# A change to a kernel

A Trainium2 kernel in raw Bass. Each change is traced through the code before it is run; then its result is given, and at the end why.

## The inputs

From the reference program:

~~~python
D_MODEL = 1024
BATCH = 1
SEQ = 512
DEPTH = 2
N_MIXERS = 2
SB_HEADS = 16
SB_HEAD_DIM = D_MODEL // SB_HEADS
Q_BLOCK = 128
HG_EXPAND = 128
HG_HEADS = D_MODEL // HG_EXPAND
HG_KEY_DIM = HG_EXPAND
HG_VAL_DIM = D_MODEL // HG_HEADS
HG_CHUNK = 64
D_FF = 4 * D_MODEL
N_SB = (DEPTH + N_MIXERS - 1) // N_MIXERS
N_HG = DEPTH // N_MIXERS
EPS = 1e-6
CHUNK = 64
CONV_K = 4
GLA_HEADS = 4
GLA_DK = 64
GLA_DV = 128
GLA_QK = GLA_HEADS * GLA_DK
GLA_WIDTH = GLA_HEADS * GLA_DV
GLA_GATE_RANK = 16
GLA_GATE_TEMP = 16.0
DIFF_HEADS = 4
DIFF_DH = 64
DIFF_DV = 2 * DIFF_DH
DIFF_QK = DIFF_HEADS * 2 * DIFF_DH
DIFF_WIDTH = DIFF_HEADS * DIFF_DV
MIX_WIDTH = GLA_WIDTH + DIFF_WIDTH
GLA_CONV_WIDTH = 2 * GLA_QK + GLA_WIDTH
SPLIT_SIZES = (GLA_QK, GLA_QK, GLA_WIDTH, GLA_GATE_RANK, GLA_WIDTH,
               DIFF_QK, DIFF_QK, DIFF_WIDTH, DIFF_WIDTH)
IN_WIDTH = 2 * GLA_QK + 2 * GLA_WIDTH + GLA_GATE_RANK + 2 * DIFF_QK + 2 * DIFF_WIDTH
_drawn_inputs = setup_inputs
def setup_inputs(seed=0):
    out = dict(first_inputs(seed))
    for name, value in second_inputs(seed + 1).items():
        if name != "x":
            out[name + "_2"] = value
    return out
def setup_inputs(seed=0):
    import zlib
    import numpy as np
    out = dict(_drawn_inputs(seed))
    spreads = {}
    factors = {'norm_gains': 2.988,
     'sb_q_gain': 8.0,
     'sb_k_gain': 8.0,
     'hg_norm_gain': 8.0,
     'b_ada_2': 3.701,
     'norm_g_2': 8.0,
     'w_gk_2': 3.286,
     'b_gk_2': 8.0,
     'gla_norm_g_2': 8.0,
     'qn_g_2': 8.0,
     'kn_g_2': 8.0,
     'lam_q1_2': 8.0,
     'lam_k1_2': 8.0,
     'lam_q2_2': 6.952,
     'lam_k2_2': 8.0,
     'diff_norm_g_2': 8.0}
    for name, (base, spread) in spreads.items():
        noise = np.random.default_rng([zlib.crc32(name.encode()), seed]).standard_normal(out[name].shape)
        drawn = base * np.exp(spread * noise) if base else spread * noise
        out[name] = __import__('jax').numpy.asarray(drawn.astype(out[name].dtype))
    for name, factor in factors.items():
        out[name] = (out[name] * factor).astype(out[name].dtype)
    return out
~~~

## The kernel

This version passes the check below. Parts that the changes do not touch are left out, as marked.

~~~python
import math
from contextlib import ExitStack
import numpy as np
import concourse.bass as bass
from concourse import mybir
P = 128
SEQ = 512
D_MODEL = 1024
KT = D_MODEL // P
ST = SEQ // P
D_FF = 4 * D_MODEL
FH = D_FF // 2 // P
# ... lines 13 to 15 left out
DH = 64
PAIRS = D_MODEL // P
HG_HEADS = D_MODEL // P
CHUNK = 64
NCH = SEQ // CHUNK
DIFF_HEADS = 4
GLA_PAIRS = 2
# ... lines 23 to 32 left out
T_ATT_O = T_ATT + 3 * PAIRS
# ... lines 34 to 37 left out
T_B2 = T_MLP1 + 2 * (FH + 2 * KT)
B2_TILES = 1 + 6 * GLA_PAIRS + 4 * DIFF_HEADS + KT
T_END = T_B2 + 2 * B2_TILES
RAW = 4
# ... lines 42 to 50 left out
M_ONES, M_HEADS, M_ID, M_NEGTRI, M_NEGONE, M_MASK = range(6)
R_ID, R_NEGTRI, R_NEGONE, R_MASK = range(4)
# ... lines 53 to 57 left out
    for name, width in [("ng00", KT), ("ng01", KT), ("ng10", KT), ("ng11", KT), ("qg", 1), ("kg", 1), ("hgg", 1),
                        ("c", KT)]:
# ... lines 60 to 62 left out
        for name, width in [("norm_g", KT), ("b_ada", MOD_TILES), ("conv", 4 * KT), ("b_gk", 2), ("gla_g", 1),
                            ("qn", 1), ("kn", 1), ("diff_g", 1), ("lam", 4)]:
# ... lines 65 to 68 left out
class At:
    def __init__(self, rep, j=None, body=0):
        if isinstance(j, int):
            rep, j = rep + j * body, None
        self.rep, self.j, self.body = rep, j, body
    def __add__(self, k):
        return At(self.rep + k, self.j, self.body)
    def of(self, mul, add=0):
        v = self.rep * mul + add
        return v if self.j is None else self.j * (self.body * mul) + v
    @property
    def v(self):
        return self.of(1)
    def map(self, mul, add=0):
        return At(self.rep * mul + add, self.j, self.body * mul)
def build_program(nc, stream, ada_w, x_in, vecs_in, mats_in, lvmask_in, wgk_in, y_out, upto="all"):
    with ExitStack() as ctx:
# ... lines 86 to 111 left out
        scr2 = sb("scr2", [P, 16, SEQ], F32)
# ... lines 113 to 116 left out
        ps_g = [psum(f"ps_g{i}", [P, SEQ]) for i in range(2)]
        ps_z = [psum(f"ps_z{i}", [P, SEQ]) for i in range(3)]
# ... lines 119 to 126 left out
        tile_used = sem("tile_used")
        x_ready = sem("x_ready")
# ... lines 129 to 141 left out
        def ev(name):
            if name not in s:
                s[name] = sem(name)
            return s[name]
        def vec(name, k=0):
            return vecs[:, VC[name] + k:VC[name] + k + 1]
        def raw_slot(t):
            return t.rep % (RAW - 1) if t.rep < T_ATT_O else (t.rep - T_ATT_O) % RAW
        def raw_count(t):
            if t.rep < T_ATT_O:
                ring, before, n = RAW - 1, 0, t.rep
            else:
                ring, n = RAW, t.rep - T_ATT_O
                before = T_ATT_O // (RAW - 1) if raw_slot(t) < RAW - 1 else 0
            v = 16 * (before + n // ring + 1)
            return v if t.j is None else t.j * (16 * (t.body // ring)) + v
        def split_hi(act, t):
            act.wait_ge(raw_in[raw_slot(t)], raw_count(t))
            if t.rep >= 2:
                act.wait_ge(tile_used, t.of(1, -1))
            nc.scalar.activation(w_hi[:, t.rep % 2], raw[:, raw_slot(t)], ACT.Copy).then_inc(whi_ready, 1)
        def split_lo(pool, t):
            pool.wait_ge(whi_ready, t.of(1, 1))
            nc.gpsimd.tensor_tensor(w_lo[:, t.rep % 2], raw[:, raw_slot(t)], w_hi[:, t.rep % 2].bitcast(F32),
                                    ALU.subtract).then_inc(wlo_ready, 1)
        def gemm(pe, t, o, rhs, kts, first, last, waits=None, free=None):
            pe.wait_ge(wlo_ready, t.of(1, 1))
            if free:
                pe.wait_ge(*free)
            bank = ps_g[o % 2]
            for n, (k, kk) in enumerate(kts):
                if waits is not None:
                    waits(pe, k)
                hi, lo = rhs(k)
                for m, (w, r) in enumerate([(w_hi, hi), (w_hi, lo), (w_lo, hi)]):
                    ins = nc.tensor.matmul(bank[:], w[:, t.rep % 2, kk], r, start=(first and n == 0 and m == 0),
                                           stop=(last and n == len(kts) - 1 and m == 2))
            if kts[-1][1] == KT - 1:
                ins.then_inc(tile_used, 1)
        def h_rhs(k):
            return h_hi[:, k], h_lo[:, k]
        def a_rhs(k):
            return a_hi(k), a_lo(k)
        ALL = [(k, k) for k in range(KT)]
# ... lines 186 to 195 left out
        def norm_act(act, n, shift=None):
            act.wait_ge(nstat_ready, n + 1)
            act.activation(rstd_x, ps_s[:], ACT.Ln, bias=small[:, 0:1], scale=1.0 / D_MODEL).then_inc(nln_done, 1)
            act.wait_ge(nln_done, n + 1)
            act.activation(rstd_x, rstd_x, ACT.Exp, scale=-0.5).then_inc(nrstd_ready, 1)
            for k in range(KT):
                act.wait_ge(h_tmp, KT * n + k + 1)
                if shift is None:
                    act.activation(h_hi[:, k], tmp_x[k % 2], ACT.Copy).then_inc(hhi_ready, 1)
                else:
                    act.activation(h_hi[:, k], tmp_x[k % 2], ACT.Identity, bias=shift(k)).then_inc(hhi_ready, 1)
        def norm_dve(dve, n, gain, shift=None, tiles_before=0):
            dve.wait_ge(nrstd_ready, n + 1)
            nc.vector.memset(acc[:], 0.0).then_inc(acc_zero, 1)
            if tiles_before:
                dve.wait_ge(tile_used, tiles_before)
            for k in range(KT):
# ... lines 213 to 216 left out
                nc.vector.scalar_tensor_tensor(tmp_x[k % 2], x[:, k], gain(k), rstd_x, ALU.mult,
                                               ALU.mult).then_inc(h_tmp, 1)
# ... lines 219 to 221 left out
        def lo_part(dve, n, k, shift):
            dve.wait_ge(hhi_ready, KT * n + k + 1)
            hi = h_hi[:, k].bitcast(F32)
            if shift is None:
                nc.vector.tensor_tensor(h_lo[:, k], tmp_x[k % 2], hi, ALU.subtract).then_inc(h_ready, 1)
            else:
                nc.vector.scalar_tensor_tensor(h_lo[:, k], tmp_x[k % 2], shift(k), hi, ALU.add,
                                               ALU.subtract).then_inc(h_ready, 1)
# ... lines 230 to 238 stand in the diff
                nc.vector.scalar_tensor_tensor(xd, bank, gate(d), xd, ALU.mult, ALU.add).then_inc(x_ready, 1)
            if squares:
                sum_dve(dve, q)
        def sum_dve(dve, q):
            dve.wait_ge(xsq_ready, q.of(1, 1))
            dve.wait_ge(acc_ready, q.v)
            nc.vector.tensor_tensor(acc[:], acc[:], xsq[q.rep % 2], ALU.add).then_inc(acc_ready, 1)
        def square_act(act, d, r, q):
            act.wait_ge(x_ready, r.of(1, 1))
# ... lines 248 to 250 left out
        def prologue_act(act):
            c3 = small[:, 16:24]
            act.activation(c3, c3, ACT.Exp, scale=-1.0).then_inc(csil_act, 1)
            act.wait_ge(csil_act, 1)
            act.activation(c3, c3, ACT.Ln, bias=1.0).then_inc(csil_act, 1)
# ... lines 256 to 259 left out
        class Unit:
# ... lines 261 to 264 left out
            def act_square(self, act, n, src):
                if n.rep:
                    act.wait_ge(self.stat_ready, n.v)
                act.activation(self.sq, src, ACT.Square).then_inc(self.sq_ready, 1)
# ... lines 269 to 274 left out
            def act_rstd(self, act, n, used, k):
# ... lines 276 to 278 left out
                act.activation(self.rstd, ps_s[:], ACT.Ln, bias=small[:, 0:1],
                               scale=1.0 / self.width).then_inc(self.ln_done, 1)
                act.wait_ge(self.ln_done, n.of(1, 1))
                act.activation(self.rstd, self.rstd, ACT.Exp, scale=-0.5).then_inc(self.rstd_ready, 1)
        class Turn:
# ... lines 284 to 286 left out
            def pe(self, pe, n, src):
# ... lines 288 to 290 left out
                for i in range(ST):
                    ins = nc.tensor.transpose(ps_t[:, i * P:(i + 1) * P], src[:, i * P:(i + 1) * P],
# ... lines 293 to 297 left out
        class LogSig:
# ... lines 299 to 306 left out
            def act(self, act, n):
                act.wait_ge(self.abs_ready, n.of(1, 1))
                act.activation(self.buf, self.buf, ACT.Exp, scale=-1.0).then_inc(self.exp_done, 1)
                act.wait_ge(self.exp_done, n.of(1, 1))
                act.activation(self.buf, self.buf, ACT.Ln, bias=1.0).then_inc(self.ln_ready, 1)
            def dve_min(self, dve, n, src, dst):
                dve.wait_ge(self.ln_ready, n.of(1, 1))
                return nc.vector.scalar_tensor_tensor(dst, src, 0.0, self.buf, ALU.min,
                                                      ALU.subtract).then_inc(self.ready, 1)
# ... lines 316 to 332 left out
        def att_z(pe, a, h):
# ... lines 334 to 338 left out
            for i in (0, 1, 3, 2):
# ... lines 340 to 343 left out
                ins = nc.tensor.matmul(ps_z[c][:, col:col + P], mats_r[:, R_ID], mats_r[:, R_MASK], start=False,
# ... lines 345 to 347 left out
        def att_tri(pe, a, h):
            H = a.map(2, h)
            def add(i, j, last=False):
                (ci, coli), (cj, colj) = Z_AT[i], Z_AT[j]
                w, col = SEQ - P * j, coli + P * (j - i)
                for n, part in enumerate((sp_hi, sp_lo)):
                    ins = nc.tensor.matmul(ps_z[ci][:, col:col + w], mats_r[:, R_NEGTRI if i == j else R_NEGONE],
# ... lines 355 to 367 left out
        def att_pv(pe, a, h):
# ... lines 369 to 373 left out
            for i in range(ST):
                c, col = Z_AT[i]
                w = SEQ - P * i
                ins = nc.tensor.matmul(ps_o[:, P * i:SEQ], vtok[a.rep % 2][:, P * i:P * i + P],
# ... lines 378 to 500 left out
        def pipelined3(eng, step, n):
# ... lines 502 to 506 left out
            step(eng, At(n - 1), At(n - 2), At(n - 3))
            step(eng, None, At(n - 1), At(n - 2))
            step(eng, None, None, At(n - 1))
        def out_steps(eng, step, T, R, Q):
            for d in range(KT):
# ... lines 512 to 520 stand in the diff
        def out_act(act, T, R, Q, squares=True, last=False, begun=False):
            def step(t, d, r, q):
                if not (begun and d.rep == 0):
                    split_hi(act, t + 1)
                if squares:
# ... lines 526 to 532 stand in the diff
            def step(t, d, r, q):
                if not (begun and d.rep == 0):
# ... lines 535 to 541 stand in the diff
            out_steps(dve, lambda t, d, r, q: resid_dve(dve, t, d, r, q, gate, squares), T, R, Q)
        r_b = [scr[:, 8], scr[:, 9]]
        s_b = [scr[:, 10], scr[:, 11]]
        relu_done, asq_ready, ahi_ready, a_ready = ev("relu_done"), ev("asq_ready"), ev("ahi_ready"), ev("a_ready")
# ... lines 546 to 554 left out
        def before(u):
# ... lines 556 to 568 left out
        def modulation_dve(dve, i):
            slot = i.rep % ADA
            dve.wait_ge(ada_in[slot], (i.rep // ADA + 1) * 16 if i.j is None else i.j * 16 + (i.rep // ADA * 16 + 16))
# ... lines 572 to 639 left out
        def ffn_dve(dve, m, T, n, R, Q):
            for half in range(2):
                for quarter in (2 * half, 2 * half + 1):
                    hi, lo = (a_hi0, a_lo0) if quarter % 2 == 0 else (a_hi1, a_lo1)
                    for j in quarter_loop(dve, m, quarter):
                        for k in range(4):
# ... lines 646 to 650 left out
                            dve.wait_ge(a_ready, before(u))
                            nc.vector.tensor_tensor(s_b[k % 2], r_b[k % 2], r_b[k % 2],
                                                    ALU.mult).then_inc(asq_ready, 1)
                            dve.wait_ge(asq_ready, u.of(1, 1))
                            dve.wait_ge(ahi_ready, u.of(1, 1))
                            nc.vector.tensor_tensor(lo[:, at], s_b[k % 2], hi[:, at].bitcast(F32),
                                                    ALU.subtract).then_inc(a_ready, 1)
# ... lines 658 to 664 stand in the diff
            dve.wait_ge(mod_ready, 2 * m + 1)
            g = vecs[:, VC[f"norm_g{m}"]:VC[f"norm_g{m}"] + KT]
            nc.vector.scalar_tensor_tensor(mod[:, m, KT:2 * KT], mod[:, m, KT:2 * KT], 1.0, g, ALU.add,
                                           ALU.mult).then_inc(mod_ready, 1)
# ... lines 669 to 685 left out
        def hg_level_pe(pe, a, n):
# ... lines 687 to 700 left out
            for i in range(ST):
                ts = slice(P * i, P * i + P)
                ins = nc.tensor.matmul(ps_z[n % 3][:, ts], k[:, ts], q[:, ts], start=True, stop=True)
            ins.then_inc(hlev_ready, 1)
        def hg_inter_pe(pe, a):
            def part(bank, col, k, j):
# ... lines 707 to 717 left out
        def hg_pv_pe(pe, a):
# ... lines 719 to 722 left out
            for i in range(ST):
                for j in range(i, ST):
                    s = sd_b[:, P * i:P * i + P] if i == j else si_b[:, P * INTER[i, j]:P * INTER[i, j] + P]
                    ins = nc.tensor.matmul(ps_o[:, P * j:P * j + P], hv[a.rep % 2][:, P * i:P * i + P], s,
# ... lines 727 to 770 left out
        def hg_front_act(act, g, part):
# ... lines 772 to 784 left out
            else:
                n = g.map(3, part - 1)
                dst, done = (qq[par], hqe_ready) if part == 2 else (sg[par], hsg_ready)
# ... lines 788 to 822 left out
        def hg_front_dve(dve, g, part, stage=0):
# ... lines 824 to 830 left out
            bank = ps_g[(part) % 2][:]
# ... lines 832 to 943 left out
        def hg_pool(pool, g, a, b):
# ... lines 945 to 949 left out
            elif a: split_lo(pool, At(T_HG_O + 1))
            for i, l in enumerate([(2, 3), (4, 5), (6, 7)]):
                if a:
                    for k in l:
                        hg_d_pool(pool, a, k)
# ... lines 955 to 996 stand in the diff
        def swish_n(c, it, l):
            return l * len(SWISH) + SWISH.index((c, it)) + 1
        def item_n(it, l, per=1):
            return (l * (GLA_PAIRS if it[0] == "gla" else DIFF_HEADS) + it[1]) * per
        def parity(it):
            return ITEMS.index(it) % 2
        res = [[scr[:, 6 * i + k] for k in range(6)] for i in range(2)]
        cv_b, bls_b, gx_b, glr_b = [scr[:, 12], scr[:, 13]], scr[:, 14], scr[:, 15], scr[:, 16]
        gb_b = [scr2[:, 0], scr2[:, 1]]
        bsq_b, brstd_b, bot_b, bvT_b = (scr2[:, 2 + i] for i in range(4))
        dec_b, ktok_b, vtok_b = scr2[:, 6], scr2[:, 7], [scr2[:, 8], scr2[:, 9]]
        st_b = scr2[:, 10:12].rearrange("p a s -> p (a s)")
        at_b = scr2[:, 6:10]
# ... lines 1010 to 1015 stand in the diff
        gdec_ready, gdec_exp, gdec_end, gk_ready = ev("gdec_ready"), ev("gdec_exp"), ev("gdec_end"), ev("gk_ready")
        gu_ready, gs_ready, go_ready = ev("gu_ready"), ev("gs_ready"), ev("go_ready")
        ds_ready, dmask_ready, dmax_ready, dneg_ready, dexp_ready = (ev("ds_ready"), ev("dmask_ready"),
                                                                     ev("dmax_ready"), ev("dneg_ready"), ev("dexp_ready"))
# ... lines 1020 to 1022 left out
        bog_ready, bohi_ready, bolo_ready = ev("bog_ready"), ev("bohi_ready"), ev("bolo_ready")
        N_BACK = 2 * GLA_PAIRS + DIFF_HEADS
        def out_n(it, m, l):
            return l * N_BACK + (2 * it[1] + m if it[0] == "gla" else 2 * GLA_PAIRS + it[1])
        def reader(tile, l):
            if tile == 0:
                return glr_ready, l + 1
# ... lines 1030 to 1036 stand in the diff
                return bstd_used, nth(STATS, ("qk"[c], ("diff", h)), l).v + 1
            if c == 2:
                return dv_ready, item_n(("diff", h), l) + 1
            return bres_ready, swish_n(c, ("diff", h), l)
        def stat_src(name, it, l):
            t = T_B2 + l * B2_TILES + FIRST_TILE[it]
# ... lines 1043 to 1048 stand in the diff
                it = s[-1]
                if s[0] == "gemm":
                    tile, half = s[1], s[2]
                    gemm(pe, At(T + tile), T + tile, h_rhs, H2 if half else H1, not half, bool(half),
                         h_waits(4 + l) if tile == 0 else None,
                         reader(tile - 2, l) if tile >= 2 and not half else None)
                elif s[0] == "gate":
                    p = s[1]
# ... lines 1057 to 1062 stand in the diff
                    if n.v:
                        pe.wait_ge(b_unit.ln_done, n.v)
                    nc.tensor.matmul(ps_s[:], mats[:, stat_src(s[1], it, l)[1]], bsq_b, start=True,
                                     stop=True).then_inc(b_unit.stat_ready, 1)
                elif s[0] == "turn":
                    src = {"k": res[parity(it)][1], 0: res[parity(it)][2], 1: res[parity(it)][3], "v": bvT_b}[s[1]]
# ... lines 1069 to 1071 left out
                    elif s[1] in (0, 1):
                        pe.wait_ge(bres_ready, swish_n(2 + s[1], it, l))
                    else:
                        pe.wait_ge(dv_ready, item_n(it, l) + 1)
                    if n.v:
                        pe.wait_ge(b_turn.done, n.v)
                    for i in range(ST):
                        ts = slice(P * i, P * i + P)
# ... lines 1080 to 1086 stand in the diff
                            ins = nc.tensor.matmul(
                                ps_z[c % 2][DH * m:DH * m + DH, P * (c // 2):P * (c // 2) + P],
                                ktok_b[r, P * (c // 2) + DH * m:P * (c // 2) + DH * m + DH],
                                vtok_b[m][r, P * (c // 2):P * (c // 2) + P], start=True, stop=True,
                                skip_group_check=True)
                    ins.then_inc(gu_ready, 1)
                elif s[0] == "read":
                    n = item_n(it, l)
                    pe.wait_ge(gs_ready, (n + 1) * NCH)
                    pe.wait_ge(bog_ready, out_n(it, 0, l))
                    pe.wait_ge(bres_ready, swish_n(0, it, l))
                    for m in range(2):
                        r = slice(DH * m, DH * m + DH)
                        for c in range(NCH):
                            cs = slice(CHUNK * c, CHUNK * c + CHUNK)
                            ins = nc.tensor.matmul((ps_o if m == 0 else ps_z[2])[:, cs], st_b[r, P * c:P * c + P],
                                                   res[parity(it)][0][r, cs], start=True, stop=True)
                        ins.then_inc(go_ready, 1)
                elif s[0] == "scores":
                    j, w = s[1], P * (s[1] + 1)
                    pe.wait_ge(bstd_used, nth(STATS, ("k", it), l).v + 1)
                    pe.wait_ge(dexp_ready, (item_n(it, l) * ST + j) * 2)
                    for m in range(2):
                        r = slice(DH * m, DH * m + DH)
                        nc.tensor.matmul(ps_z[m][:, 0:w], res[parity(it)][0][r, P * j:P * j + P],
                                         res[parity(it)][1][r, 0:w], start=True, stop=True).then_inc(ds_ready, 1)
                elif s[0] == "attn":
# ... lines 1114 to 1116 left out
                    for i in range(j + 1):
                        ts = slice(P * i, P * i + P)
                        ins = nc.tensor.transpose(ps_z[2][:, ts], p_b[j % 2][0][:, ts], mats[:, M_ID])
                    ins.then_inc(dturned, 1)
                elif s[0] == "pv":
                    pe.wait_ge(dat_ready, (item_n(it, l) + 1) * ST)
                    pe.wait_ge(bog_ready, out_n(it, 0, l))
                    for i in range(ST):
                        ins = nc.tensor.matmul(ps_o[:, P * i:SEQ], res[parity(it)][2][:, P * i:P * i + P],
                                               at_b[:, i, P * i:SEQ], start=(i == 0), stop=(i == ST - 1))
                    ins.then_inc(dpv_ready, 1)
        def b2_act(act, l):
            T = T_B2 + l * B2_TILES
            for s in STEPS:
                it = s[-1]
                if s[0] == "gemm" and s[2] == 0:
                    split_hi(act, At(T + s[1] + 1))
# ... lines 1134 to 1145 stand in the diff
                    tile = FIRST_TILE[it] + s[1]
                    act.wait_ge(tile_used, T + tile + 1)
                    bank = ps_g[(T + tile) % 2][:]
                    if s[1] < 2:
                        b_unit.act_square(act, nth(STATS, ("qk"[s[1]], it), l), bank)
                    else:
                        n = nth(TURNS, ("v", it), l)
# ... lines 1153 to 1159 stand in the diff
                        act.wait_ge(go_ready, item_n(it, l, 2) + s[1] + 1)
                        b_unit.act_square(act, n, src[:])
# ... lines 1162 to 1168 stand in the diff
                        act.wait_ge(bog_ready, k + 1)
                        act.activation(a_hi0[:, k % N_BACK], bot_b, ACT.Copy).then_inc(bohi_ready, 1)
                elif s[0] == "decay":
                    act.wait_ge(gdec_ready, item_n(it, l) + 1)
                    act.activation(dec_b, dec_b, ACT.Exp, scale=-1.0 / 16).then_inc(gdec_exp, 1)
                    act.wait_ge(gs_ready, item_n(it, l) * NCH)
                    act.activation(sml[:, 0:NCH], gb_b[it[1]][:, CHUNK - 1:SEQ:CHUNK], ACT.Exp,
                                   scale=1.0 / 16).then_inc(gdec_end, 1)
# ... lines 1177 to 1187 left out
        def b2_silu_dve(dve, l, c, it, src):
            dve.wait_ge(bexp_ready, swish_n(c, it, l))
            dst = res[parity(it)][c]
            scale = float(DH) ** -0.5 if it[0] == "gla" and c == 0 else 1.0
# ... lines 1192 to 1207 stand in the diff
                        cs = slice(CHUNK * c, CHUNK * c + CHUNK)
                        nc.vector.tensor_tensor_scan(gb_b[p][:, cs], mats[:, M_ONES, 0:CHUNK], gx_b[:, cs], 0.0,
                                                     ALU.mult, ALU.add).then_inc(gb_ready, 1)
                elif s[0] == "evac" and (it[0] == "gla" or s[1] == 3):
                    tile, c = FIRST_TILE[it] + s[1], s[1]
# ... lines 1213 to 1245 stand in the diff
                    dve.wait_ge(b_unit.rstd_ready, n + 1)
                    if s[1] in ("q", "k"):
                        gain = vec(f"qn{l}") if s[1] == "q" else small[:, 3 + l:4 + l]
                        nc.vector.scalar_tensor_tensor(res[parity(it)]["qk".index(s[1])], src[:], gain, brstd_b,
                                                       ALU.mult, ALU.mult).then_inc(bstd_used, 1)
# ... lines 1251 to 1253 left out
                    gain = vec(f"gla_g{l}") if it[0] == "gla" else small[:, 5 + l:6 + l]
                    dve.wait_ge(bolo_ready, k)
                    nc.vector.scalar_tensor_tensor(bot_b, src[:], gain, brstd_b, ALU.mult,
                                                   ALU.mult).then_inc(bstd_used, 1)
# ... lines 1258 to 1270 stand in the diff
                    nc.vector.tensor_tensor(k, k, dec_b, ALU.mult).then_inc(gk_ready, 1)
                elif s[0] == "update":
                    n = item_n(it, l)
# ... lines 1274 to 1276 left out
                    for c in range(NCH):
# ... lines 1278 to 1280 left out
                        else:
                            dve.wait_ge(gs_ready, n * NCH + c)
                            nc.vector.scalar_tensor_tensor(st_b[:, P * c:P * c + P], st_b[:, P * (c - 1):P * c],
                                                           sml[:, c:c + 1], u, ALU.mult, ALU.add).then_inc(gs_ready, 1)
                elif s[0] == "scores":
                    j, w = s[1], P * (s[1] + 1)
                    for m in range(2):
# ... lines 1288 to 1290 left out
                        nc.vector.memset(ps_z[m][0:CHUNK, w - CHUNK:w], NEG).then_inc(dmask_ready, 1)
                        dve.wait_ge(dmask_ready, n + 1)
                        nc.vector.reduce_max(sml[:, 16 + k:17 + k], ps_z[m][:, 0:w], AX.X).then_inc(dmax_ready, 1)
                        dve.wait_ge(dmax_ready, n + 1)
                        nc.vector.tensor_scalar(sml[:, 24 + k:25 + k], sml[:, 16 + k:17 + k], -1.0, None,
                                                ALU.mult).then_inc(dneg_ready, 1)
# ... lines 1297 to 1301 left out
                    nc.vector.tensor_scalar(sml[:, 41 + 2 * j:42 + 2 * j], sml[:, 41 + 2 * j:42 + 2 * j],
                                            sml[:, 48 + l:49 + l], None, ALU.mult).then_inc(dscale_ready, 1)
                    p0, p1 = p_b[j % 2][0][:, 0:w], p_b[j % 2][1][:, 0:w]
                    nc.vector.tensor_scalar(p0, p0, sml[:, 40 + 2 * j:41 + 2 * j], None, ALU.mult).then_inc(dp_ready, 1)
                    dve.wait_ge(dp_ready, n + 1)
                    dve.wait_ge(dscale_ready, n + 1)
                    nc.vector.scalar_tensor_tensor(p0, p1, sml[:, 41 + 2 * j:42 + 2 * j], p0, ALU.mult,
                                                   ALU.add).then_inc(dattn_ready, 1)
                elif s[0] == "attn":
# ... lines 1311 to 1313 left out
                    nc.vector.tensor_copy(at_b[:, 0:j + 1, P * j:P * j + P],
                                          ps_z[2][:, 0:P * (j + 1)].rearrange("p (i q) -> p i q", q=P)
                                          ).then_inc(dat_ready, 1)
        def b2_pool(pool, l):
            T = T_B2 + l * B2_TILES
# ... lines 1319 to 1324 stand in the diff
                    pool.wait_ge(gk_ready, item_n(it, l))
                    g = blocks(gb_b[it[1]], CHUNK)
                    nc.gpsimd.tensor_tensor(blocks(dec_b, CHUNK), g,
                                            g[:, :, CHUNK - 1:CHUNK].to_broadcast([P, NCH, CHUNK]),
# ... lines 1329 to 1335 left out
        def _(sp):
# ... lines 1337 to 1356 left out
            for k in range(KT):
                sp.wait_ge(x_ready, R_LAST[upto] - KT + k + 1)
# ... lines 1359 to 1361 left out
        def _(pe):
# ... lines 1363 to 1367 left out
            out_pe(pe, T_ATT_O, 0, KT, lambda e, k: e.wait_ge(olo_ready, 2 * PAIRS) if k == KT - 1 else None)
# ... lines 1369 to 1371 left out
            if on("hg"):
                norm_pe(pe, 2)
                pipelined3(pe, hg_pe, HG_HEADS)
                out_begun_pe(pe, T_HG_O, 3 * KT, lambda e, k: e.wait_ge(holo_ready, k + 1), OUT_C)
            if on("mlp1"):
                norm_pe(pe, 3)
                ffn_pe(pe, 1, T_MLP1, 3, 4 * KT, 4 * KT)
# ... lines 1379 to 1386 stand in the diff
            act.wait_ge(matr_ready, 6)
            prologue_act(act)
            for k in range(KT):
# ... lines 1390 to 1400 left out
            if on("hg"):
                norm_act(act, 2)
                pipelined3(act, hg_act, HG_HEADS)
                out_act(act, T_HG_O, 3 * KT, 3 * KT, begun=True)
            if on("mlp1"):
                norm_act(act, 3)
                ffn_act(act, 1, T_MLP1, 3, 4 * KT, 4 * KT)
# ... lines 1408 to 1414 stand in the diff
            nc.vector.memset(small[:, 0:1], EPS).then_inc(matr_ready, 1)
            dve.wait_ge(const_in, 64)
            nc.vector.tensor_copy(mats_r[:], mats[:, M_ID:M_ID + 4]).then_inc(matr_ready, 1)
            nc.vector.tensor_scalar(small[:, 1:2], vec("kg"), float(DH) ** -0.5, None, ALU.mult).then_inc(matr_ready, 1)
            c = vecs[:, VC["c"]:VC["c"] + KT]
            absolute(small[:, 16:24], c).then_inc(matr_ready, 1)
            for l in range(2):
# ... lines 1422 to 1425 left out
                nc.vector.tensor_tensor(sml[:, 52 + 2 * l:54 + 2 * l], q, k, ALU.mult).then_inc(matr_ready, 1)
# ... lines 1427 to 1434 left out
            nc.vector.tensor_tensor(csil, c, small[:, 16:24], ALU.mult).then_inc(csil_dve, 1)
            dve.wait_ge(csil_act, 4)
            for l in range(2):
                nc.vector.tensor_scalar(sml[:, 60:61], sml[:, 56 + 2 * l:57 + 2 * l], LAM_INIT[l], None,
                                        ALU.add).then_inc(lam_ready, 1)
# ... lines 1440 to 1464 left out
        def _(pool):
# ... lines 1466 to 1470 left out
            if on("hg"):
                pipelined3(pool, hg_pool, HG_HEADS)
                out_pool(pool, T_HG_O, 3 * KT, 3 * KT, begun=True)
            if on("mlp1"):
# ... lines 1475 to 1481 stand in the diff
        return np.stack(picked)
    def ffn(w1, w2):
        out = []
        for half in range(2):
            out.append(tiles(w1, [half * FH * P + P * i for i in range(FH)]))
            rows = w2[half * FH * P:(half + 1) * FH * P]
            up, down = tiles(rows[:D_MODEL], [P * d for d in range(KT)]), tiles(rows[D_MODEL:], [P * d for d in range(KT)])
# ... lines 1489 to 1538 left out
~~~

## The check

Each version is built for the chip and then run in the instruction-level simulator with its race detector on. The run must end, and the outputs must be finite and agree with the reference within bounds. A version can fail by a data race, a semaphore race, a deadlock, NaN or inf, wrong values, a read of memory that it has not written, or a refusal by the build. The simulator fills memory that was never written with NaN and refuses most reads of bytes that still belong to an earlier tile.

## Change 1, to the kernel above

~~~diff
--- before.py
+++ after.py
@@ -230,9 +230,9 @@
         def h_waits(n):
             return lambda pe, k: pe.wait_ge(h_ready, KT * n + k + 1)
         xsq = [scr[:, 12], scr[:, 13]]
-        def resid_dve(dve, t, d, r, q, gate=None, squares=True):
+        def resid_dve(dve, t, d, r, q, gate=None, squares=True, down=False):
             dve.wait_ge(tile_used, t.of(1, 1))
-            xd, bank = x[:, d.v], ps_g[d.rep % 2][:]
+            xd, bank = x[:, d.v], ps_g[(d if down else t).rep % 2][:]
             if gate is None:
                 nc.vector.tensor_tensor(xd, bank, xd, ALU.add).then_inc(x_ready, 1)
             else:
@@ -512,9 +512,9 @@
                 step(At(T + d), At(d), At(R + d), At(Q + d))
         def out_begun_pe(pe, T, R, ready, kts):
             for d in range(2):
-                gemm(pe, At(T + d), d, a_rhs, kts, False, True, ready)
+                gemm(pe, At(T + d), T + d, a_rhs, kts, False, True, ready)
             for d in range(2, KT):
-                gemm(pe, At(T + d), d, a_rhs, ALL, True, True, None, (x_ready, R + d - 1))
+                gemm(pe, At(T + d), T + d, a_rhs, ALL, True, True, None, (x_ready, R + d - 1))
         def out_pe(pe, T, R, Q, waits):
             out_steps(pe, lambda t, d, r, q: gemm(pe, t, d.rep, a_rhs, ALL, True, True, waits,
                                                   (x_ready, r.of(1, -1)) if r.rep else None), T, R, Q)
@@ -526,7 +526,7 @@
                     square_act(act, d, r, q)
             if last:
                 for d in range(KT - 1):
-                    step(At(T + d), None, None, None)
+                    step(At(T + d), At(d), None, None)
             else:
                 out_steps(act, step, T, R, Q)
         def out_pool(pool, T, R, Q, last=False, begun=False):
@@ -535,7 +535,7 @@
                     split_lo(pool, t + 1)
             if last:
                 for d in range(KT - 1):
-                    step(At(T + d), None, None, None)
+                    step(At(T + d), At(d), None, None)
             else:
                 out_steps(pool, step, T, R, Q)
         def out_dve(dve, T, R, Q, gate=None, squares=True):
@@ -658,7 +658,7 @@
                 with dve.Fori(0, KT // 2) as j:
                     for k in range(2):
                         t, d, r, q = ffn_down_tile(T, R, Q, half, j, k)
-                        resid_dve(dve, t + 1, d, r, q, None, half == 1)
+                        resid_dve(dve, t + 1, d, r, q, None, half == 1, True)
             dve.wait_ge(ada_used, MOD_TILES * (m + 1))
             nc.vector.tensor_tensor(mod[:, m], ps_t[:, 0:MOD_TILES], vecs[:, VC[f"b_ada{m}"]:VC[f"b_ada{m}"] + MOD_TILES],
                                     ALU.add).then_inc(mod_ready, 1)
@@ -955,42 +955,57 @@
                 if g: split_lo(pool, t + (i + 2))
         ITEMS = [("gla", p) for p in range(GLA_PAIRS)] + [("diff", h) for h in range(DIFF_HEADS)]
         FIRST_TILE = {it: 1 + 6 * it[1] if it[0] == "gla" else 1 + 6 * GLA_PAIRS + 4 * it[1] for it in ITEMS}
-        GLA_BACK = [[("decay",)], [("turn", "k")], [("turn", 0)], [("turn", 1)], [("update",)], [("read",)],
-                    [("stat", 0)], [("stat", 1)]]
-        DIFF_BACK = [[("scores", 0)], [("scores", 1)], [("attn", 0), ("scores", 2)], [("attn", 1), ("scores", 3)],
-                     [("attn", 2)], [("attn", 3)], [("pv",)], [("stat", "o")]]
+        OWN = {"gla": {}, "diff": {1: [("evac", 0)], 2: [("stat", "q")], 3: [("evac", 1)], 4: [("stat", "k")],
+                                   5: [("evac", 2)], 6: [("turn", "v")], 7: [("evac", 3)], 8: [("evac2", 3)],
+                                   9: [("evac3", 3)]}}
+        for _c in range(6):
+            for _i, _name in enumerate(("evac", "evac2", "evac3")):
+                OWN["gla"].setdefault(2 * _c + 1 + _i, []).insert(0, (_name, _c))
+        BACK = {("gla", "gla"): {0: [("decay",)], 1: [("decay2",)], 2: [("turn", 0)], 4: [("turn", 1)],
+                                 6: [("turn", "k")], 8: [("update",)], 10: [("read",), ("square", 0)],
+                                 11: [("stat", 0), ("square", 1)], 12: [("olo", 0)], 13: [("stat", 1)],
+                                 14: [("olo", 1)]},
+                ("gla", "diff"): {0: [("decay",)], 1: [("decay2",), ("turn", 0)], 2: [("turn", 1)],
+                                  3: [("turn", "k")], 4: [("update",)], 6: [("read",), ("square", 0)],
+                                  7: [("stat", 0), ("square", 1)], 8: [("olo", 0)], 9: [("stat", 1)],
+                                  10: [("olo", 1)]},
+                ("diff", "diff"): {0: [("scores", 0)], 1: [("scores", 1)], 2: [("attn", 0), ("scores", 2)],
+                                   4: [("attn", 1), ("scores", 3)], 5: [("attn", 2)], 7: [("attn", 3)],
+                                   8: [("pv",), ("square", "o")], 9: [("stat", "o")], 10: [("olo", "o")]}}
+        DRAIN = [[(0, 0, 3)], [(1, 0, 3)], [(0, 3, 5)], [(1, 3, 4)], [(1, 4, 6)], [(0, 5, 6)], [(0, 6, 7)], [(1, 6, 7)]]
         def schedule():
             steps = [("gemm", 0, 0), ("gemm", 0, 1), ("gate_in",)]
+            left = {}
             before = None
             for it in ITEMS + [None]:
-                back = [] if before is None else (GLA_BACK if before[0] == "gla" else DIFF_BACK)
+                n = 0 if it is None else (12 if it[0] == "gla" else 8)
+                due = [list(left.get(i, [])) for i in range(16)]
+                if it:
+                    for i in OWN[it[0]]:
+                        due[i] += [s + (it,) for s in OWN[it[0]][i]]
+                    if it[0] == "gla":
+                        due[2].append(("gate", it[1]))
+                        due[3].insert(0, ("gate2", it[1]))
+                if before:
+                    back = BACK[before[0], it[0] if it else "diff"]
+                    for i in back:
+                        due[i] += [s + (before,) for s in back[i]]
+                for half in range(n):
+                    steps.append(("gemm", FIRST_TILE[it] + half // 2, half % 2))
+                    steps += due[half]
+                left = {i - n: due[i] for i in range(n, 16) if due[i]}
                 if it is None:
-                    steps += [s + (before,) for part in back for s in part]
-                    break
-                n = 6 if it[0] == "gla" else 4
-                late = []
-                for half in range(2 * n):
-                    tile = half // 2
-                    steps.append(("gemm", FIRST_TILE[it] + tile, half % 2))
-                    if half % 2 == 0:
-                        steps += late
-                        late = []
-                    else:
-                        steps.append(("evac", tile, it))
-                        if it[0] == "diff":
-                            late = {0: [("stat", "q", it)], 1: [("stat", "k", it)], 2: [("turn", "v", it)],
-                                    3: []}[tile]
-                    if half == 1 and before is None:
-                        steps += [("gate", 0), ("gate", 1)]
-                    for i, part in enumerate(back):
-                        if (i + 1) * 2 * n // 8 - 1 == half:
-                            steps += [s + (before,) for s in part]
+                    steps.append(("split",))
+                    for i in range(16):
+                        steps += due[i]
+                        if i < len(DRAIN):
+                            steps += [("out",) + d for d in DRAIN[i]]
                 before = it
             return steps
         STEPS = schedule()
         STATS = [s[1:] for s in STEPS if s[0] == "stat"]
         TURNS = [s[1:] for s in STEPS if s[0] == "turn"]
-        SWISH = [s[1:] for s in STEPS if s[0] == "evac" and (s[2][0] == "gla" or s[1] == 3)]
+        SWISH = [s[1:] for s in STEPS if s[0] == "evac3"]
         SILUS = [s if s[0] == "gate" else s[1:] for s in STEPS if s[0] == "gate" or s[1:] in SWISH and s[0] == "evac"]
         def nth(order, key, l):
             return At(l * len(order) + order.index(key))
@@ -1010,6 +1025,7 @@
         p_b = [[scr2[:, 10 + 2 * j + m] for m in range(2)] for j in range(2)]
         b_ls, b_turn = LogSig("b_ls", bls_b), Turn("b_turn")
         b_unit = Unit("b_unit", M_HEADS, DH, bsq_b, brstd_b)
+        cv_first = ev("cv_first")
         bstd_used, bexp_ready, bres_ready, cv_done, dv_ready = (ev("bstd_used"), ev("bexp_ready"), ev("bres_ready"),
                                                                 ev("cv_done"), ev("dv_ready"))
         glr_ready, gate_ready, gx_ready, gb_ready = ev("glr_ready"), ev("gate_ready"), ev("gx_ready"), ev("gb_ready")
@@ -1030,7 +1046,7 @@
             if tile < FIRST_TILE["diff", 0]:
                 p, c = divmod(tile - 1, 6)
                 if c < 4:
-                    return cv_done, (l * GLA_PAIRS + p) * 16 + 4 * c + 4
+                    return cv_done, (l * GLA_PAIRS + p) * 12 + 3 * c + 3
                 return bres_ready, swish_n(c, ("gla", p), l)
             h, c = divmod(tile - FIRST_TILE["diff", 0], 4)
             if c < 2:
@@ -1043,6 +1059,10 @@
             if name in ("q", "k"):
                 return ps_g[(t + "qk".index(name)) % 2], M_HEADS, DH
             return (ps_z[2] if name == 1 else ps_o), M_ONES, P
+        def conv_tile(c, it):
+            return {0: it[1], 1: 2 + it[1], 2: 4 + 2 * it[1], 3: 5 + 2 * it[1]}[c]
+        def silu_src(c, it, l):
+            return cv_b[c % 2] if it[0] == "gla" and c < 4 else ps_g[(T_B2 + l * B2_TILES + FIRST_TILE[it] + c) % 2][:]
         def b2_pe(pe, l):
             T = T_B2 + l * B2_TILES
             for s in STEPS:
@@ -1057,6 +1077,11 @@
                     pe.wait_ge(glr_ready, l + 1)
                     nc.tensor.matmul(ps_z[p][:], wgk[:, l, P * p:P * p + P], glr_b[0:GATE_RANK], start=True,
                                      stop=True).then_inc(gate_ready, 1)
+                elif s[0] == "out":
+                    d, k0, k1 = s[1:]
+                    tile = B2_TILES - KT + d
+                    gemm(pe, At(T + tile), T + tile, a_rhs, ALL[k0:k1], k0 == 0, False,
+                         lambda e, k: e.wait_ge(bolo_ready, l * N_BACK + k + 1), reader(tile - 2, l) if k0 == 0 else None)
                 elif s[0] == "stat":
                     n = nth(STATS, s[1:], l)
                     pe.wait_ge(b_unit.sq_ready, n.v + 1)
@@ -1080,7 +1105,7 @@
                         ins = nc.tensor.transpose(ps_t[:, ts], src[:, ts], mats[:, M_ID])
                     ins.then_inc(b_turn.turned, 1)
                 elif s[0] == "update":
-                    pe.wait_ge(b_turn.done, nth(TURNS, (1, it), l).v + 1)
+                    pe.wait_ge(b_turn.done, nth(TURNS, ("k", it), l).v + 1)
                     for c in range(NCH):
                         r = slice(CHUNK * (c % 2), CHUNK * (c % 2) + CHUNK)
                         for m in range(2):
@@ -1134,12 +1159,25 @@
                 elif s[0] == "gate_in":
                     act.wait_ge(tile_used, T + 1)
                     act.activation(glr_b[0:GATE_RANK], ps_g[T % 2][0:GATE_RANK], ACT.Copy).then_inc(glr_ready, 1)
+                elif s[0] == "split":
+                    split_hi(act, At(T + B2_TILES - KT + 1))
                 elif s[0] == "gate":
+                    p = s[1]
+                    act.wait_ge(gate_ready, l * 2 + p + 1)
+                    act.wait_ge(gb_ready, (l * 2 + p) * NCH)
+                    act.activation(gx_b, ps_z[p][:], ACT.Identity, bias=vec(f"b_gk{l}", p)).then_inc(gx_ready, 1)
                     b_ls.act(act, nth(SILUS, s, l))
                 elif s[0] == "evac" and (it[0] == "gla" or s[1] == 3):
-                    n = nth(SILUS, s[1:], l)
-                    b_ls.act(act, n)
-                    act.wait_ge(b_ls.ready, n.v + 1)
+                    c = s[1]
+                    if c < 4 and it[0] == "gla":
+                        act.wait_ge(tile_used, T + FIRST_TILE[it] + c + 1)
+                        if swish_n(c, it, l) > 2:
+                            act.wait_ge(bres_ready, swish_n(c, it, l) - 2)
+                        act.activation(cv_b[c % 2], ps_g[(T + FIRST_TILE[it] + c) % 2][:], ACT.Copy,
+                                       scale=vec(f"conv{l}", 3 * KT + conv_tile(c, it))).then_inc(cv_first, 1)
+                    b_ls.act(act, nth(SILUS, s[1:], l))
+                elif s[0] == "evac2":
+                    act.wait_ge(b_ls.ready, nth(SILUS, s[1:], l).v + 1)
                     dst = res[parity(it)][s[1]]
                     act.activation(dst, dst, ACT.Exp).then_inc(bexp_ready, 1)
                 elif s[0] == "evac":
@@ -1153,7 +1191,7 @@
                         if n.v:
                             act.wait_ge(b_turn.turned, n.v)
                         act.activation(bvT_b, bank, ACT.Copy).then_inc(dv_ready, 1)
-                elif s[0] == "stat":
+                elif s[0] == "square":
                     n = nth(STATS, s[1:], l)
                     src, mat, width = stat_src(s[1], it, l)
                     if s[1] in (0, 1):
@@ -1162,7 +1200,9 @@
                     elif s[1] == "o":
                         act.wait_ge(dpv_ready, item_n(it, l) + 1)
                         b_unit.act_square(act, n, src[:])
-                    b_unit.width = width
+                elif s[0] == "stat":
+                    n = nth(STATS, s[1:], l)
+                    b_unit.width = stat_src(s[1], it, l)[2]
                     b_unit.act_rstd(act, n, bstd_used, n.v)
                     if s[1] not in ("q", "k"):
                         k = out_n(it, s[1] if it[0] == "gla" else 0, l)
@@ -1192,16 +1232,14 @@
             nc.vector.scalar_tensor_tensor(dst, dst, scale, src, ALU.mult, ALU.mult).then_inc(bres_ready, 1)
         def b2_dve(dve, l):
             T = T_B2 + l * B2_TILES
-            held = None
             for s in STEPS:
                 it = s[-1]
                 if s[0] == "gate":
                     p, n = s[1], nth(SILUS, s, l)
-                    dve.wait_ge(gate_ready, l * 2 + p + 1)
-                    dve.wait_ge(gb_ready, (l * 2 + p) * NCH)
-                    nc.vector.tensor_scalar(gx_b, ps_z[p][:], vec(f"b_gk{l}", p), None, ALU.add).then_inc(gx_ready, 1)
                     dve.wait_ge(gx_ready, l * 2 + p + 1)
                     b_ls.dve_abs(dve, n, gx_b)
+                elif s[0] == "gate2":
+                    p, n = s[1], nth(SILUS, ("gate", s[1]), l)
                     b_ls.dve_min(dve, n, gx_b, gx_b)
                     dve.wait_ge(b_ls.ready, n.v + 1)
                     for c in range(NCH):
@@ -1213,33 +1251,22 @@
                     n = nth(SILUS, (c, it), l)
                     bank = ps_g[(T + tile) % 2]
                     dve.wait_ge(tile_used, T + tile + 1)
-                    src = bank[:]
+                    src = silu_src(c, it, l)
                     if it[0] == "gla" and c < 4:
-                        src = cv_b[c % 2]
-                        feat = {0: it[1], 1: 2 + it[1], 2: 4 + 2 * it[1], 3: 5 + 2 * it[1]}[c]
-                        done = (l * GLA_PAIRS + it[1]) * 16 + 4 * c
-                        for tap in range(4):
-                            wt = vec(f"conv{l}", (3 - tap) * KT + feat)
-                            if tap == 0:
-                                if swish_n(c, it, l) > 2:
-                                    dve.wait_ge(bres_ready, swish_n(c, it, l) - 2)
-                                ins = nc.vector.tensor_scalar(src, bank[:], wt, None, ALU.mult)
-                            else:
-                                dve.wait_ge(cv_done, done + tap)
-                                ins = nc.vector.scalar_tensor_tensor(src[:, tap:SEQ], bank[:, 0:SEQ - tap], wt,
-                                                                     src[:, tap:SEQ], ALU.mult, ALU.add)
-                            ins.then_inc(cv_done, 1)
-                        if held:
-                            b2_silu_dve(dve, *held)
-                        dve.wait_ge(cv_done, done + 4)
-                    elif held:
-                        b2_silu_dve(dve, *held)
+                        dve.wait_ge(cv_first, (l * GLA_PAIRS + it[1]) * 4 + c + 1)
+                        done = (l * GLA_PAIRS + it[1]) * 12 + 3 * c
+                        for tap in range(1, 4):
+                            if tap > 1:
+                                dve.wait_ge(cv_done, done + tap - 1)
+                            nc.vector.scalar_tensor_tensor(src[:, tap:SEQ], bank[:, 0:SEQ - tap],
+                                                           vec(f"conv{l}", (3 - tap) * KT + conv_tile(c, it)),
+                                                           src[:, tap:SEQ], ALU.mult, ALU.add).then_inc(cv_done, 1)
+                        dve.wait_ge(cv_done, done + 3)
                     b_ls.dve_abs(dve, n, src)
-                    b_ls.dve_min(dve, n, src, res[parity(it)][c])
-                    held = (l, c, it, src)
-                    if c == 3 and it[0] == "diff" or c == 5:
-                        b2_silu_dve(dve, *held)
-                        held = None
+                elif s[0] == "evac2":
+                    b_ls.dve_min(dve, nth(SILUS, s[1:], l), silu_src(s[1], it, l), res[parity(it)][s[1]])
+                elif s[0] == "evac3":
+                    b2_silu_dve(dve, l, s[1], it, silu_src(s[1], it, l))
                 elif s[0] == "stat":
                     n = nth(STATS, s[1:], l).v
                     src = stat_src(s[1], it, l)[0]
@@ -1258,13 +1285,15 @@
                     dve.wait_ge(bstd_used, n + 1)
                     z = res[parity(it)][4 + m] if it[0] == "gla" else res[parity(it)][3]
                     nc.vector.tensor_tensor(bot_b, bot_b, z, ALU.mult).then_inc(bog_ready, 1)
+                elif s[0] == "olo":
+                    k = out_n(it, s[1] if it[0] == "gla" else 0, l)
                     dve.wait_ge(bohi_ready, k + 1)
                     nc.vector.tensor_tensor(a_lo0[:, k % N_BACK], bot_b, a_hi0[:, k % N_BACK].bitcast(F32),
                                             ALU.subtract).then_inc(bolo_ready, 1)
                 elif s[0] == "turn":
                     dst = {"k": ktok_b, 0: vtok_b[0], 1: vtok_b[1], "v": res[parity(it)][2]}[s[1]]
                     b_turn.dve(dve, nth(TURNS, s[1:], l), dst)
-                elif s[0] == "decay":
+                elif s[0] == "decay2":
                     dve.wait_ge(gdec_exp, item_n(it, l) + 1)
                     dve.wait_ge(bres_ready, swish_n(1, it, l))
                     k = res[parity(it)][1]
@@ -1319,6 +1348,8 @@
             for s in STEPS:
                 if s[0] == "gemm" and s[2] == 0:
                     split_lo(pool, At(T + s[1] + 1))
+                elif s[0] == "split":
+                    split_lo(pool, At(T + B2_TILES - KT + 1))
                 elif s[0] == "decay":
                     it = s[-1]
                     pool.wait_ge(gb_ready, (l * 2 + it[1] + 1) * NCH)
@@ -1379,8 +1410,8 @@
             for l in range(2 if on("all") else 0):
                 norm_pe(pe, 4 + l)
                 b2_pe(pe, l)
-                out_pe(pe, T_B2 + l * B2_TILES + B2_TILES - KT, (6 + l) * KT, (5 + l) * KT,
-                       lambda e, k: e.wait_ge(bolo_ready, (l + 1) * N_BACK) if k == KT - 1 else None)
+                out_begun_pe(pe, T_B2 + l * B2_TILES + B2_TILES - KT, (6 + l) * KT,
+                             lambda e, k: e.wait_ge(bolo_ready, (l + 1) * N_BACK), ALL[KT - 1:])
         @block.scalar
         def _(act):
             act.preload_act_table_set(EXP_LN)
@@ -1408,7 +1439,7 @@
             for l in range(2 if on("all") else 0):
                 norm_act(act, 4 + l, lambda k: mod[:, l, k:k + 1])
                 b2_act(act, l)
-                out_act(act, T_B2 + l * B2_TILES + B2_TILES - KT, (6 + l) * KT, (5 + l) * KT, l == 0, l == 1)
+                out_act(act, T_B2 + l * B2_TILES + B2_TILES - KT, (6 + l) * KT, (5 + l) * KT, l == 0, l == 1, True)
         @block.vector
         def _(dve):
             nc.vector.memset(acc[:], 0.0).then_inc(acc_zero, 1)
@@ -1475,7 +1506,7 @@
                 ffn_pool(pool, 1, T_MLP1, 3, 4 * KT, 4 * KT)
             for l in range(2 if on("all") else 0):
                 b2_pool(pool, l)
-                out_pool(pool, T_B2 + l * B2_TILES + B2_TILES - KT, (6 + l) * KT, (5 + l) * KT, l == 1)
+                out_pool(pool, T_B2 + l * B2_TILES + B2_TILES - KT, (6 + l) * KT, (5 + l) * KT, l == 1, True)
 def lay_out(np, a):
     def tiles(w, cols):
         picked = [w[:, c:c + P].reshape(KT, P, P).transpose(1, 0, 2).reshape(P, KT * P) for c in cols]
~~~

### Trace

1. Hunks in order.
 - `resid_dve` reads bank `t.rep % 2`, or `d.rep` when `down`.
 - `out_begun_pe` writes bank `T + d`.
 - The `last` loops of `out_act` and `out_pool` pass `At(d)`, and `ffn_dve` passes `True` for `down`.
 - `schedule` is rebuilt: `evac/evac2/evac3`, `gate/gate2`, `decay/decay2`, `square/stat/olo`, `split`, `out`, spills through `left`.
 - `cv_first` is new; `cv_done` counts 12 per pair.
 - The first conv tap and the gate bias move from the vector to the scalar engine.
 - `update` waits on turn `k`.
 - The b2 output uses `out_begun_pe`, with `begun=True` on act and pool.

2. Do writer and reader banks still agree? In block 2 the first output tile is T+29, since `B2_TILES` = 1+12+16+8 = 37. Both the `out` steps and `out_begun_pe` write `ps_g[(T+29+d)%2]`, and `resid_dve` reads `t.rep % 2` with t = T+29+d. FFN keeps d on the read side. Attention still writes by `d.rep` and is now read by t, so `T_ATT_O` must be even; HG needs the same of `T_HG_O`. `T_ATT` and `T_HG_O` are in unprinted lines. `T_ATT_O` equals `T_ATT` + 24, and added spans such as 2*(16+16)=64 are even. No printed line makes either odd.

3. Do the partial output groups add up? d=0 takes k 0-3, 3-5, 5-6, 6-7; d=1 takes 0-3, 3-4, 4-6, 6-7. Both reach k=6, and `ALL[KT - 1:]` adds k=7. `start` is set only at `k0 == 0`. `kts[-1][1] == KT - 1` first holds in the closing call, so `tile_used` rises once per tile. The two groups sit in different banks. Their first writes wait for `reader(27)` (`dv_ready`) and `reader(28)` (`bres_ready`), so tiles 27 and 28 have been read.

4. Are weight tiles split exactly once? Tile T+29 is split at the gemm of tile 28 (`s[1] + 1`), T+30 at `split`, and `begun and d.rep == 0` skips the duplicate. The split of T+30 waits for `tile_used` T+29, which follows tile 28. With l=1, d runs 0..6, so the last split is T'+7. Counts balance on scalar and GpSimd queues alike.

5. Schedule by hand, gla. Tile c fills at halves 2c and 2c+1, `evac` c at 2c+1, `evac2` at 2c+2, `evac3` at 2c+3. Half 2 holds `evac2 0`, `gate`; half 3 holds `gate2`, `evac 1`, `evac3 0`. The single `bls_b` therefore sees abs, min, abs, min, even at the gate: min of c=0, abs of gate, min of gate, abs of c=1. For c=5, `evac2` spills to the next item's half 0, ahead of its `evac 0` at half 1. `SILUS` follows `evac` order, and `SWISH` the same item order.

6. Conv counts. Act writes `cv_b[c % 2]` after `tile_used` and, for c=2 in l=0, after `bres_ready` 1, which is `evac3 0` at half 3, before `evac 2` at half 5. DVE waits for `cv_first` c+1; tap 2 waits for done+1, tap 3 for done+2, abs for done+3. `reader` uses 3c+3, matching three vector taps; act's own read precedes them through `cv_first`. Act and DVE thus never read that bank together. `Copy` takes the conv column as a `[P,1]` scale, an operand form the Trainium skill gives ACTIVATE.

7. Gate: act waits for `gate_ready` and `gb_ready`, writes `gx_b` and raises `gx_ready`; DVE waits for that. The waits removed from DVE reappear on act. `ps_z[1]` of gate 1 (gla1 half 2) is rewritten by gla0's `update` at half 8, behind `b_turn.done` of turn `k`, which DVE raises after its gate step. Closed.

8. Is `bsq_b` overwritten early? Squares and stats alternate: gla1 in diff0 has square 0 at 6, stat 0 then square 1 at 7, stat 1 at 9. That last spills to diff1 half 1, where `left` comes before `evac 0`. `act_square` also waits for `stat_ready` n. `STATS` order equals square order.

9. Riskiest overlap: gla1's stat 1 reads `ps_z[2]` on DVE in diff1 half 1, while diff0's scores 0 already ran in half 0, so `dattn_ready` can permit `attn 0` to overwrite `ps_z[2]` in half 2. Is that ordered? In half 1, act does stat 1, which waits for `bog_ready` k+1, raised by DVE after its read of `ps_z[2]`. Only then does act square diff1's q. PE's `stat q` in half 2 stands before `attn 0` and waits for `sq_ready` n.v+1. So `attn 0` follows the read. The unprinted waits of `attn` are not needed for this.

10. Other reuse. `p_b` aliases `st_b`: act's square 1 waited for both `go_ready` counts before act writes exponentials. `at_b` aliases `ktok_b`/`vtok_b`: DVE's `update` follows `gu_ready`. For diff0, `pv` runs at diff2 half 0, and diff1's `attn 0` copy follows DVE's stat o at half 1, whose rstd depends on `dpv_ready`. `ps_o` is guarded by `bog_ready`. `res[0][3]` is rewritten at diff2 half 8, after stat o. gla0's z in `res[0][4]` and `[5]` is untouched by diff0.

11. Deadlock? Engines follow one list and wait on same or earlier entries. Diff1 tile 1 (half 2) needs diff0's `evac3 3`, at diff1 half 1. `olo` precedes each following output stat, so `bolo_ready` k is met. Out (0,6,7) needs bolo 7, diff2's `olo` at drain entry 2, ahead of entry 6. The closing k=7 needs diff3's `olo` at entry 10, ahead of `out_begun_pe`. No cycle appears.

12. The z of diff3 written at drain entry 1 and used at entry 9 on the same engine: PE's out (1,0,3) waits for that `bres_ready`, PE's later stat o follows it, and DVE waits for rstd, so the write is ordered.

13. Weighing: no failing line was found. The riskiest new access is `attn 0` onto `ps_z[2]`, closed by `pe.wait_ge(b_unit.sq_ready, n.v + 1)` behind act's `bog_ready` wait. Remaining doubt is the parity of the hidden tile bases and the hidden waits. The forecast is a pass.

Verdict before the run: it passes the check (chance of passing: 79 in 100).

### Result

The version passed the check.

## Why change 1 passed

A near version failed with a data race:

~~~text
RaceCondition: Single-core race (core 0)
READ(scr2) without proper synchronization with prior op WRITE(scr2) which is DVE instruction #1081, but this READ is only synchronized with DVE instructions through #1079.
Prior Instruction I-13444 : DVE TensorCopy wait:S[b_turn_turned]>=3 out=[dt.float32@scr2_set+3584:[[8192, 128], [1, 512]]] in=[dt.float32@ps_t_set:[[512, 128], [1, 512]]]  update:S[b_turn_done]++1
[cut]
~~~

From that version to this one:

~~~diff
--- before.py
+++ after.py
@@ -973,5 +973,5 @@
                                    4: [("attn", 1), ("scores", 3)], 5: [("attn", 2)], 7: [("attn", 3)],
                                    8: [("pv",), ("square", "o")], 9: [("stat", "o")], 10: [("olo", "o")]}}
-        DRAIN = [[(0, 0, 3)], [(1, 0, 3)], [(0, 3, 5), (1, 3, 4)], [], [(1, 4, 6)], [(0, 5, 7)], [], [(1, 6, 7)]]
+        DRAIN = [[(0, 0, 3)], [(1, 0, 3)], [(0, 3, 5)], [(1, 3, 4)], [(1, 4, 6)], [(0, 5, 6)], [(0, 6, 7)], [(1, 6, 7)]]
         def schedule():
             steps = [("gemm", 0, 0), ("gemm", 0, 1), ("gate_in",)]
@@ -981,8 +981,4 @@
                 n = 0 if it is None else (12 if it[0] == "gla" else 8)
                 due = [list(left.get(i, [])) for i in range(16)]
-                if before:
-                    back = BACK[before[0], it[0] if it else "diff"]
-                    for i in back:
-                        due[i] += [s + (before,) for s in back[i]]
                 if it:
                     for i in OWN[it[0]]:
@@ -991,4 +987,8 @@
                         due[2].append(("gate", it[1]))
                         due[3].insert(0, ("gate2", it[1]))
+                if before:
+                    back = BACK[before[0], it[0] if it else "diff"]
+                    for i in back:
+                        due[i] += [s + (before,) for s in back[i]]
                 for half in range(n):
                     steps.append(("gemm", FIRST_TILE[it] + half // 2, half % 2))
@@ -998,7 +998,7 @@
                     steps.append(("split",))
                     for i in range(16):
+                        steps += due[i]
                         if i < len(DRAIN):
                             steps += [("out",) + d for d in DRAIN[i]]
-                        steps += due[i]
                 before = it
             return steps
@@ -1106,5 +1106,5 @@
                     ins.then_inc(b_turn.turned, 1)
                 elif s[0] == "update":
-                    pe.wait_ge(b_turn.done, nth(TURNS, (1, it), l).v + 1)
+                    pe.wait_ge(b_turn.done, nth(TURNS, ("k", it), l).v + 1)
                     for c in range(NCH):
                         r = slice(CHUNK * (c % 2), CHUNK * (c % 2) + CHUNK)
~~~

The easy place to break was the reordering of the transposes. Before this change `GLA_BACK` ran `("turn", "k")`, 0, 1, so waiting for turn 1 covered all three, since the `b_turn` steps run in order on one engine. The new `BACK` runs 0, 1, "k". `update` reads both `ktok_b` and `vtok_b`, so it must wait for "k": `pe.wait_ge(b_turn.done, nth(TURNS, ("k", it), l).v + 1)`. For the first GLA pair in l = 0 that is a count of 3.

The near version kept `(1, it)`, a count of 2. Its message names a DVE TensorCopy waiting on `b_turn_turned` >= 3, the third turn, writing `scr2` at 3584 = 7 × 512. That is `scr2[:, 7]`, `ktok_b`. The reader is cut off; it is likely the `update` matmul, which takes `ktok_b` as its operand. The message shows that read ordered through DVE #1079 only, while the copy is #1081.

The deciding rule, from code and message: a cross-engine read needs a wait that covers the last write to its bytes, on that write's increment or on one ordered after it. The near diff also changed the drain and the order within a half; the message ties to neither, and they were not run separately.

On a chip. No chip run of this version is shown, and a pass in the simulator leaves that open.

The trace in hindsight. Step 7 came nearest to the deciding line: it quotes the wait as "behind `b_turn.done` of turn `k`", but uses it only to protect `ps_z[1]`. No step says that `ktok_b` is now written last of the three turns, or that the old wait on turn 1 would leave it unordered; step 13 names `ps_z[2]` as riskiest instead. Recounted and right: tile T+29 from 37 - 8, bolo 7 for out (0,6,7), diff3's `olo` at entry 10. Step 2 rested on hidden tile bases and the hidden HG partial sums, and step 10's "DVE's `update` follows `gu_ready`" on left-out lines; the simulator pass settles these doubts for the check only.

To carry over. When a change reorders producers that share one counting semaphore, recompute every wait that named the formerly last producer, and check it covers each buffer its consumer reads.
